# A change to a kernel

A Trainium2 kernel in Tile. Each change is traced through the code before it is run; then its result is given, and at the end why.

## The inputs

From the reference program:

~~~python
D_MODEL = 1024
BATCH = 1
SEQ = 256
DEPTH = 2
GRID_W = 64
CTX_LEN = 256
CHUNK = 64
MIX_W = D_MODEL
N_BRANCH = 3
RET_HEADS = 4
RET_DK = 256
RET_DV = MIX_W // RET_HEADS
MLSTM_HEADS = 4
MLSTM_DK = 128
MLSTM_DV = MIX_W // MLSTM_HEADS
GDN_HEADS = 8
GDN_DK = 128
GDN_DV = MIX_W // GDN_HEADS
CONV_K = 5
D_FF = 4 * D_MODEL
ROPE_BASE = 10000.0
LN_EPS = 1e-5
RMS_EPS = 1e-6
DN_ALPHA = (2 * DEPTH) ** 0.25
DN_BETA = (8 * DEPTH) ** -0.25
RET_WIDTHS = (RET_HEADS * RET_DK, RET_HEADS * RET_DK, MIX_W, MIX_W)
MLSTM_WIDTHS = (MLSTM_HEADS * MLSTM_DK, MLSTM_HEADS * MLSTM_DK, MIX_W, MIX_W, 2 * MLSTM_HEADS, 2 * MLSTM_HEADS)
GDN_QKV_W = 2 * GDN_HEADS * GDN_DK + MIX_W
GDN_WIDTHS = (GDN_QKV_W, MIX_W, 2 * GDN_HEADS, 2 * GDN_HEADS)
GATE_W = N_BRANCH * D_MODEL
GROUP_WIDTHS = (sum(RET_WIDTHS), sum(MLSTM_WIDTHS), sum(GDN_WIDTHS), GATE_W)
IN_DIM = sum(GROUP_WIDTHS)
kernel_name = 'hybrid_ret_mlstm_gdn_prefix_block'
_drawn_inputs = setup_inputs
def setup_inputs(seed: int = 0) -> dict:
    key = jax.random.key(seed)
    ks = jax.random.split(key, 24)
    f32 = jnp.float32
    def nrm(k, shape, scale):
        return jax.random.normal(k, shape, f32) * scale
    ret_h = jnp.arange(RET_HEADS, dtype=f32)
    ret_base = jnp.log(-jnp.log1p(-(2.0 ** (-5.0 - ret_h))))
    dt_init = jnp.exp(jax.random.uniform(ks[12], (DEPTH, 2, GDN_HEADS), f32, np.log(1e-3), np.log(1e-1)))
    return {
        'x': nrm(ks[0], (BATCH, SEQ, D_MODEL), 1.0),
        'c': nrm(ks[1], (BATCH, D_MODEL), 1.0),
        'ctx': nrm(ks[2], (BATCH, CTX_LEN, D_MODEL), 1.0),
        'c_ctx': nrm(ks[3], (D_MODEL,), 1.0),
        'w_ada': nrm(ks[4], (DEPTH, D_MODEL, 6 * D_MODEL), D_MODEL ** -0.5),
        'b_ada': nrm(ks[5], (DEPTH, 6 * D_MODEL), 0.02),
        'w_in': nrm(ks[6], (DEPTH, D_MODEL, IN_DIM), D_MODEL ** -0.5),
        'conv_w': nrm(ks[7], (DEPTH, CONV_K, GDN_QKV_W), CONV_K ** -0.5),
        'ret_decay': ret_base + nrm(ks[8], (DEPTH, 2, RET_HEADS), 0.05),
        'mlstm_i_bias': nrm(ks[9], (DEPTH, 2, MLSTM_HEADS), 0.1),
        'mlstm_f_bias': jnp.linspace(3.0, 6.0, MLSTM_HEADS, dtype=f32) + nrm(ks[10], (DEPTH, 2, MLSTM_HEADS), 0.1),
        'gdn_a_log': jnp.log(jax.random.uniform(ks[11], (DEPTH, 2, GDN_HEADS), f32, 1.0, 16.0)),
        'gdn_dt_bias': dt_init + jnp.log(-jnp.expm1(-dt_init)),
        'mlstm_norm_w': 1.0 + nrm(ks[13], (DEPTH, MIX_W), 0.02),
        'gdn_norm_w': 1.0 + nrm(ks[14], (DEPTH, GDN_DV), 0.02),
        'w_branch': nrm(ks[15], (DEPTH, N_BRANCH, MIX_W, D_MODEL), MIX_W ** -0.5),
        'w_out': nrm(ks[16], (DEPTH, D_MODEL, D_MODEL), D_MODEL ** -0.5 * DN_BETA),
        'ln1_g': 1.0 + nrm(ks[17], (DEPTH, D_MODEL), 0.02),
        'ln1_b': nrm(ks[18], (DEPTH, D_MODEL), 0.02),
        'w_mlp1': nrm(ks[19], (DEPTH, D_MODEL, D_FF), D_MODEL ** -0.5),
        'w_mlp2': nrm(ks[20], (DEPTH, D_FF, D_MODEL), D_FF ** -0.5 * DN_BETA),
        'ln2_g': 1.0 + nrm(ks[21], (DEPTH, D_MODEL), 0.02),
        'ln2_b': nrm(ks[22], (DEPTH, D_MODEL), 0.02),
    }
def setup_inputs(seed=0):
    import zlib
    import numpy as np
    out = dict(_drawn_inputs(seed))
    spreads = {}
    factors = {'mlstm_i_bias': 8.0, 'mlstm_norm_w': 30.277, 'gdn_norm_w': 23.047}
    for name, (base, spread) in spreads.items():
        noise = np.random.default_rng([zlib.crc32(name.encode()), seed]).standard_normal(out[name].shape)
        drawn = base * np.exp(spread * noise) if base else spread * noise
        out[name] = jnp.asarray(drawn.astype(out[name].dtype))
    for name, factor in factors.items():
        out[name] = (out[name] * factor).astype(out[name].dtype)
    return out
~~~

## The kernel

This version passes the check below. Parts that the changes do not touch are left out, as marked.

~~~python
import math
from contextlib import ExitStack, nullcontext
import numpy as np
import concourse.bass as bass
import concourse.tile as tile
from concourse import mybir
F32 = mybir.dt.float32
F32R = mybir.dt.float32r
BF16 = mybir.dt.bfloat16
AF = mybir.ActivationFunctionType
ALU = mybir.AluOpType
DEPTH = 2
D = 1024
L = 512
NT = 4
ALPHA = (2 * DEPTH) ** 0.25
LN_EPS = 1e-5
RMS_EPS = 1e-6
C_RET = 0
C_ML = 4096
C_GDN = 7184
C_GATE = 11312
NEG = -1e30
_INS = ['x', 'c', 'ctx', 'c_ctx', 'w_ada', 'b_ada', 'w_in', 'conv_w', 'ret_decay', 'mlstm_i_bias',
        'mlstm_f_bias', 'gdn_a_log', 'gdn_dt_bias', 'mlstm_norm_w', 'gdn_norm_w', 'w_branch', 'w_out',
        'ln1_g', 'ln1_b', 'w_mlp1', 'w_mlp2', 'ln2_g', 'ln2_b']
def shape_constants():
    import ml_dtypes
    f = np.float32
    k = {}
    i = np.arange(128)
    up = (i[:, None] <= i[None, :]).astype(f)
    misc = np.stack([np.eye(128, dtype=f), up, up.T.copy(), np.ones((128, 128), f)], 1)
    k['misc'] = np.ascontiguousarray(misc)
    b = np.zeros((128, 3, 128), f)
    b[:, 0] = np.eye(128)
    b[:, 1] = np.where(up > 0, 0.0, NEG)
    b[:, 2] = np.where(up.T > 0, 0.0, NEG)
    k['miscb'] = b.astype(ml_dtypes.bfloat16)
    upm, lom = up > 0, up.T > 0
    mm = np.zeros((6, 128, 128), f)
    for li, sz in enumerate((16, 32, 64)):
        blk, pair = i // sz, i // (2 * sz)
        same = blk[:, None] == blk[None, :]
        odd = (blk % 2 == 1)[:, None]
        mm[2 * li] = (pair[:, None] == pair[None, :]) & ~same
        mm[2 * li + 1] = same & np.where(odd, upm, lom)
    k['mmask'] = np.ascontiguousarray(mm.transpose(1, 0, 2)).astype(ml_dtypes.bfloat16)
    u = np.arange(384) - 128
    v = (u[None, :] - i[:, None]).astype(f)
    toep = np.stack([np.maximum(v, 0), np.maximum(-v, 0), 256 + v, 256 - v, (v == 0).astype(f)], 1)
    k['toep'] = np.ascontiguousarray(toep.astype(f))
    fr = (f(10000.0) ** (-np.arange(64, dtype=f) / f(64))).astype(f)
    il = np.arange(256)
    rope = np.zeros((128, 2, 2, 256), f)
    for ax, pos in enumerate((il // 64, il % 64)):
        ang = (pos.astype(f)[None, :] * fr[:, None]).astype(f)
        c, s = np.cos(ang).astype(f), np.sin(ang).astype(f)
        rope[:, ax, 0] = np.concatenate([c, c], 0)
        rope[:, ax, 1] = np.concatenate([s, -s], 0)
    k['rope'] = rope
    sel = np.zeros((4, 32, 4, 2), f)
    for j in range(4):
        sel[j, [0, 2, 4], j, 0] = 1
        sel[j, [1, 3, 4], j, 1] = 1
    k['sel5'] = sel.reshape(128, 8)
    rows = np.zeros((128, 24), f)
    for j in range(24):
        r = j if j < 16 else 48 + j
        rows[r, j] = rows[r + 32, j] = 1
    k['rows'] = rows
    sg = np.zeros((128, 4), f)
    sg[0:16, 0] = 1.0
    sg[32:40, 0] = -1.0
    sg[32:36, 1] = 1.0
    sg[36:40, 2] = 1.0
    sg[:, 3] = -0.5
    k['sgn'] = sg
    return k
class Net:
    def __init__(self, ctx, tc, I, out, K):
        self.tc, self.nc, self.I, self.out, self.K = tc, tc.nc, I, out, K
        self.uid = 0
        P = lambda n, **kw: ctx.enter_context(tc.tile_pool(name=n, bufs=1, **kw))
        self.sb = P("sb")
        self.ps = P("ps", space=bass.MemoryType.PSUM)
        self.dr = P("dr", space=bass.MemoryType.DRAM)
        self.consts()
    BUFS = dict(raw=3, wh=3, wl=3, ci=2, p=16, t=3, b=6, s1=5, s2=3, mg=8, v=3, my=2, vi=4,
                V=2, cR=2, cX=2, cXd=2, cS=4, sm=20)
    def T(self, tag, shape=(128, 512), dt=F32, bufs=None):
        self.uid += 1
        return self.sb.tile(list(shape), dt, name=f"{tag}_{self.uid}", tag=tag,
                            bufs=bufs or self.BUFS.get(tag, 1))
    PB = dict(mm=2, tr=2, gr=2, ch=2)
    def PS(self, tag, shape=(128, 512)):
        self.uid += 1
        return self.ps.tile(list(shape), F32, name=f"ps{tag}_{self.uid}", tag="ps" + tag, bufs=self.PB[tag])
    def act(self, out, in_, func=AF.Identity, scale=1.0, bias=0.0, accum=None):
        if accum is None:
            return self.nc.scalar.activation(out, in_, func, bias=bias, scale=scale)
        else:
            return self.nc.scalar.activation(out, in_, func, bias=bias, scale=scale, accum_out=accum)
    def tt(self, out, a, b, op=ALU.mult, eng=None):
        (eng or self.nc.vector).tensor_tensor(out, a, b, op=op)
    def ts(self, out, a, s1, s2=None, op0=ALU.mult, op1=None, eng=None):
        if op1 is None:
            (eng or self.nc.vector).tensor_scalar(out, a, s1, None, op0=op0)
        else:
            (eng or self.nc.vector).tensor_scalar(out, a, s1, s2, op0=op0, op1=op1)
    def stt(self, out, a, s, b, op0=ALU.mult, op1=ALU.add):
        self.nc.vector.scalar_tensor_tensor(out, a, s, b, op0=op0, op1=op1)
    def tp(self, out, in_, ident=None):
        self.nc.tensor.transpose(out, in_, ident if ident is not None else self.ident)
    def mm(self, out, lhsT, rhs, start=True, stop=True):
        self.nc.tensor.matmul(out, lhsT, rhs, start=start, stop=stop)
    def consts(self):
        nc, K = self.nc, self.K
        m = self.T("kmisc", (128, 4, 128))
        nc.sync.dma_start(m, K['misc'])
        self.ident, self.tri_u, self.tri_l, self.ones = (m[:, j, :] for j in range(4))
        self.sel5 = self.T("ksel", (128, 8))
        nc.sync.dma_start(self.sel5, K['sel5'])
        self.sgn = self.T("ksgn", (128, 4))
        nc.sync.dma_start(self.sgn, K['sgn'])
        self.mhalf = self.sgn[:, 3:4]
        rw = self.T("krw", (128, 24))
        nc.sync.dma_start(rw, K['rows'])
        self.rows = self.T("krows", (128, 24), F32R)
        nc.scalar.copy(self.rows, rw)
        self.tri = [self.tri_u, self.tri_l]
        self.modc = {}
        self.early = 0
    def consts2(self):
        nc, K = self.nc, self.K
        mb = self.T("kmiscb", (128, 3, 128), BF16)
        nc.sync.dma_start(mb, K['miscb'])
        self.identb = mb[:, 0, :]
        self.negm = [mb[:, 1, :], mb[:, 2, :]]
        mk = self.T("kmmask", (128, 6, 128), BF16)
        nc.sync.dma_start(mk, K['mmask'])
        self.mmask = mk
        self.aident = self.T("kaid", (128, 128))
        self.ts(self.aident, self.ident, ALPHA)
        zrow = self.T("p", (128, 512))
        nc.gpsimd.memset(zrow, 0.0)
        self.imgs = []
        for j in range(2):
            im = self.dr.tile([4, 129, 128], F32, name=f"img{j}", tag=f"img{j}", bufs=1)
            nc.sync.dma_start(im[:, 0:128, :].rearrange("u p i -> p u i"), zrow.rearrange("p (u i) -> p u i", u=4))
            self.imgs.append(im)
        self.img_n = 0
    @staticmethod
    def diag(t):
        return bass.AP(tensor=t.tensor, offset=t.offset, ap=[[2064, 32], [128, 16], [1, 16]])
    def rpow(self, out, in_, eps, n):
        self.ts(out, in_, eps, op0=ALU.add)
        e = self.mhalf
        if n > 1:
            e = e.to_broadcast([128, n]) if len(out.shape) == 2 else None
        self.tt(out, out, e, op=ALU.pow, eng=self.nc.gpsimd)
    def split(self, hi, lo, src):
        self.nc.scalar.copy(hi, src)
        self.tt(lo, src, hi.bitcast(F32), op=ALU.subtract)
    def W(self, ap, nk=8):
        n = ap.shape[1]
        raw = self.T("raw", (128, nk, n))
        self.nc.sync.dma_start(raw, ap.rearrange("(k p) n -> p k n", p=128))
        return self.wsplit(raw)
    def wsplit(self, raw):
        hi = self.T("wh", raw.shape, F32R)
        lo = self.T("wl", raw.shape, F32R)
        n = raw.shape[1] // 4 if raw.shape[1] > 2 else 1
        for j in range(raw.shape[1] // n):
            s = slice(j * n, (j + 1) * n)
            self.split(hi[:, s], lo[:, s], raw[:, s])
        return hi, lo
    def mm3(self, ps, w, xs, t0=0, n=L, clear=True):
        hi, lo = w
        xh, xl = xs
# ... lines 181 to 190 left out
    def mm3_all(self, w, xs):
        ps = self.PS("gr" if self.early == 1 else "mm")
        if self.early:
            self.early -= 1
            first = self.whole(self.mm3(ps[:, 0:256], w, xs, 0, 256))
            with self.tc.issue_after(first.ins):
                self.whole(self.mm3(ps[:, 256:], w, xs, 256, 256, clear=False))
        else:
            yield from self.mm3(ps, w, xs)
        return ps
    def projg(self, ap, xs, t0=0, t1=L):
        n = t1 - t0
        w = self.W(ap)
        if n == L:
            return (yield from self.mm3_all(w, xs))
        ps = self.PS("mm")[:, :n]
        yield from self.mm3(ps, w, xs, t0, n)
        return ps
    def proj(self, *a):
        return self.whole(self.projg(*a))
    COL = 1 / 2400
    MM = 128 * 4 * COL
    @staticmethod
    def whole(gen):
        while True:
            try:
                next(gen)
            except StopIteration as e:
                return e.value
    def start(self, gen, delay=0.0):
        th = [self.clk + delay, gen]
        self.threads.append(th)
        return th
    def pump(self):
        i = 0
        while i < len(self.threads):
            th = self.threads[i]
            i += 1
            if th[0] <= self.clk:
                r = next(th[1], None)
                i = 0
                if r is None:
                    self.threads.remove(th)
                else:
                    self.clk += r[0]
                    th[0] = self.clk + r[1]
    def stream(self, gen):
        for c in gen:
            self.clk += c[0] if isinstance(c, tuple) else c
            self.pump()
    def drain_all(self):
        while self.threads:
            self.drain(self.threads[0])
    def drain(self, th):
        while th in self.threads:
            self.clk = max(self.clk, min(x[0] for x in self.threads))
            self.pump()
    def cond(self):
        nc, I = self.nc, self.I
        cr = self.T("sc1", (16, 128))
        nc.sync.dma_start(cr[0:8, :], I['c'].rearrange("o (k p) -> (o k) p", p=128))
        nc.sync.dma_start(cr[8:16, :], I['c_ctx'].rearrange("(k p) -> k p", p=128))
        th = self.T("jk", (16, 128))
        self.act(th, cr, AF.Tanh, scale=0.5)
        self.stt(cr, th, 1.0, cr, op0=ALU.add, op1=ALU.mult)
        self.ts(cr, cr, 0.5)
        ps = self.PS("tr")[:, :16]
        self.tp(ps, cr, self.ident[:16, :16])
        cs = self.T("cs", (128, 16))
        self.nc.vector.tensor_copy(cs, ps)
        c4 = self.T("c4", (128, 8, 4), F32R)
        v = cs.rearrange("p (w k) -> p k w", w=2)
        c4v = c4.rearrange("p k (h w) -> p k h w", h=2)
        nc.scalar.copy(c4v[:, :, 0, :], v)
        self.tt(c4v[:, :, 1, :], v, c4v[:, :, 0, :].bitcast(F32), op=ALU.subtract)
        self.c4 = c4
        c2 = self.T("c2", (128, 8, 2))
        self.nc.vector.tensor_copy(c2, v)
        self.c2 = c2
    def ada(self, l, sec, half=None, exact=False, bank="mm", gap=0.0, tag="raw", after=None):
        nc, I = self.nc, self.I
        if (l, sec) not in self.modc:
# ... lines 273 to 309 left out
    def feed(self, todo, gap):
        for a in todo:
            yield from self.ada(*a, bank="gr", gap=gap)
    def stats(self, src, n, eps=LN_EPS):
        nch = (n + 511) // 512
        st = self.T("sm", (128, nch, 6))
        for j in range(nch):
            self.nc.vector.bn_stats(st[:, j, :], src[:, j * 512:min(n, (j + 1) * 512)])
        mv = self.T("sm", (128, 2))
        self.nc.vector.bn_aggr(mv, st)
        rs = self.T("sm", (128, 1))
        self.rpow(rs, mv[:, 1:2], eps, 1)
        return mv, rs
    def normed(self, src):
        mv, rs = self.stats(src, 1024)
        self.ts(src, src, mv[:, 0:1], rs, op0=ALU.subtract, op1=ALU.mult)
        return src
    def ln_begin(self, l, s_shift, s_scale):
        self.mod = self.modc[l, s_shift], self.modc[l, s_scale]
        nsh = self.T("nsh", (128, 8, 2))
        self.ts(nsh, self.mod[0], -1.0)
        self.mod += (nsh,)
        self.h = [self.T(f"hh{k}", dt=F32R) for k in range(8)], [self.T(f"hl{k}", dt=F32R) for k in range(8)]
    def ln_T(self, xn, pr):
        sh, sc, nsh = self.mod
        hh, hl = self.h
        which = 1 - pr
        c = slice(256 * pr, 256 * pr + 256)
        for k2 in range(4):
            ps = self.PS("tr").rearrange("p (k n) -> p k n", k=2)
            for kk in range(2):
                for ti in range(2):
                    k = 2 * k2 + kk
                    self.tp(ps[:, kk, ti * 128:(ti + 1) * 128], xn[2 * pr + ti][:, k * 128:(k + 1) * 128])
            for kk in range(2):
                k = 2 * k2 + kk
                s, b, nb = (t[:, k, which:which + 1] for t in (sc, sh, nsh))
                self.last_T = self.act(hh[k][:, c], ps[:, kk, :], AF.Identity, scale=s, bias=b)
                tm = self.T("s1", (128, 256))
                if kk == 0:
                    self.ts(tm, ps[:, kk, :], s, b, op0=ALU.mult, op1=ALU.add)
                    self.tt(hl[k][:, c], tm, hh[k][:, c].bitcast(F32), op=ALU.subtract, eng=self.nc.gpsimd)
                else:
                    self.act(tm, hh[k][:, c].bitcast(F32), AF.Identity, bias=nb)
                    self.stt(hl[k][:, c], ps[:, kk, :], s, tm, op0=ALU.mult, op1=ALU.subtract)
            yield 2 * self.MM, 0.3
    def post_begin(self, resid, g, b, tiles):
        nc = self.nc
        self.gbt = []
        for a in (g, b):
            t = self.T("b", (128, 1024))
            nc.sync.dma_start(t, a.partition_broadcast(128))
            self.gbt.append(t)
        self.res = {t: resid(t) for t in tiles}
        self.pn = {}
    def post_half(self, uT, t, hf, last):
        rh = self.res[t][:, hf * 512:(hf + 1) * 512]
        if not hf:
# ... lines 368 to 381 left out
        pss.append(ps)
    def post_norm(self, ts, out, last=False):
        nc = self.nc
        gt, bt = self.gbt
        sm = {t: self.T("sm", (128, 4)) for t in ts}
# ... lines 387 to 410 left out
        for t in ts:
# ... lines 412 to 414 left out
            else:
                self.tt(sm[t][:, 2:3], sm[t][:, 0:1], rs2[t])
                self.act(r, r, AF.Identity, scale=rs2[t], bias=sm[t][:, 2:3])
    def norm_seg(self, uT, pr, hf, out, last=False):
        for t in (2 * pr, 2 * pr + 1):
            self.post_half(uT, t, hf, last)
            yield (8 if last else 2) * self.MM, 0.5
        if hf:
            self.post_norm((2 * pr, 2 * pr + 1), out, last)
            if not last:
                yield 0.0, self.D_LN
                yield from self.ln_T(self.res, pr)
    def small_cols(self, l):
        nc, I = self.nc, self.I
        cw = self.T("sc1", (120, 128))
        nc.sync.dma_start(cw, I['conv_w'][l].rearrange("t (k p) -> (t k) p", p=128))
        pw = self.PS("tr")[:, :120]
        self.tp(pw, cw, self.ident[:120, :120])
        self.cw = self.T("cw", (128, 5, 24))
        self.ts(self.cw, pw.rearrange("p (t k) -> p t k", t=5), 0.5)
        nw = self.T("sc1", (9, 128))
        nc.sync.dma_start(nw[0:8, :], I['mlstm_norm_w'][l].rearrange("(k p) -> k p", p=128))
        nc.sync.dma_start(nw[8:9, :], I['gdn_norm_w'][l:l + 1, :])
        pn = self.PS("tr")[:, :9]
        self.tp(pn, nw, self.ident[:9, :9])
        self.nw = self.T("nw", (128, 9))
        self.ts(self.nw, pn, 0.5)
        lg = self.T("lg", (128, 8))
        nc.sync.dma_start(lg, I['ret_decay'][l].rearrange("d h -> (d h)").partition_broadcast(128))
        self.act(lg, lg, AF.Exp)
        self.ts(lg, lg, -1.0)
        self.lg = lg
    def small_proj(self, l):
        nc, I = self.nc, self.I
        w = I['w_in'][l]
        raw = self.T("raw", (128, 8, 128))
        nc.gpsimd.memset(raw, 0.0)
        wv = lambda c, n: w[:, c:c + n].rearrange("(k p) n -> p k n", p=128)
        nc.sync.dma_start(raw[:, :, 0:16], wv(C_GDN + 4112, 16))
        nc.sync.dma_start(raw[:, :, 32:40], wv(C_ML + 3080, 8))
        nc.sync.dma_start(raw[:, :, 64:72], wv(C_ML + 3072, 8))
        nc.sync.dma_start(raw[:, :, 96:112], wv(C_GDN + 4096, 16))
        self.clk += 8 * 1536 * self.COL
        return self.whole(self.mm3_all(self.wsplit(raw), self.h))
    def small(self, l, ps):
        nc, I = self.nc, self.I
# ... lines 461 to 471 left out
        R = lambda: self.T("p", (128, 512))
# ... lines 473 to 477 left out
        self.ts(u[q], t[q], 1.0, op0=ALU.add)
# ... lines 479 to 483 left out
        self.tt(xs[q], xs[q], t[q], op=ALU.subtract)
# ... lines 485 to 493 left out
        for w_, (rows, src) in enumerate(((slice(0, 16), xs), (slice(96, 112), bt))):
            pg = self.PS("tr")[:, :64].rearrange("p (c n) -> p c n", c=4)
            for c in range(4):
                self.tp(pg[:, c, :], src[rows, c * 128:(c + 1) * 128], self.ident[rows, rows])
            nc.vector.tensor_copy(gb[:, w_], pg)
        self.gtok, self.btok = gb[:, 0], gb[:, 1]
        yield 0.9, 0.8
        pc = self.PS("tr")[:, :128].rearrange("p (w c n) -> p w c n", w=2, c=4)
        for d in range(2):
            hs = slice(8 * d, 8 * d + 8)
            self.mm(pc[:, 0, :, hs], self.tri[d], self.gtok[:, :, hs])
        self.mm(pc[:, 1], self.ones, self.gtok)
        yield 1.3, 0.3
        rw = self.T("rw", (128, 512), F32R)
        nc.gpsimd.memset(rw.bitcast(F32), 0.0)
        z = self.T("gz", (128, 2, 4, 16))
        nc.gpsimd.memset(z, 0.0)
        pr_ = self.PS("tr")
        for d in range(2):
            hs = slice(8 * d, 8 * d + 8)
            nc.vector.tensor_copy(z[:, d, :, hs], self.gtok[:, :, hs])
        for c in range(4):
            for d in range(2):
                self.mm(pr_[0:16, c * 128:(c + 1) * 128], z[:, d, c, :], self.tri[d], start=(d == 0), stop=(d == 1))
        yield 8 * self.MM, 0.3
        nc.scalar.copy(rw[0:16], pr_[0:16])
        self.tt(rw[32:48], pr_[0:16], rw[0:16].bitcast(F32), op=ALU.subtract)
        self.rw = rw
        gs = self.T("gs", (128, 5, 4, 16))
        self.ngc, self.negc, self.egc, self.egl, self.edl = (gs[:, j] for j in range(5))
        self.ts(self.ngc, pc[:, 0], -1.0)
        self.act(self.egc, pc[:, 0], AF.Exp)
        self.act(self.egl, pc[:, 1], AF.Exp)
        self.tt(self.edl, pc[:, 1], self.ngc, op=ALU.add)
        self.act(self.edl, self.edl, AF.Exp)
        self.ts(self.negc, self.egc, -1.0)
        lf = xs
# ... lines 531 to 536 left out
        s1, s2 = self.sgn[m, 1:2], self.sgn[m, 2:3]
# ... lines 538 to 540 left out
        self.tt(a[m], ir[m], Bf[m], op=ALU.subtract)
# ... lines 542 to 547 left out
        self.tt(Bf[m], Bf[m], Mf[m], op=ALU.add)
        self.act(Bf[m], Bf[m], AF.Exp, scale=-1.0)
        yield 0.0, self.D_SM[1]
        pa = self.PS("tr")[:, :64].rearrange("p (w c n) -> p w c n", w=2, c=4)
        for c in range(4):
            self.tp(pa[:, 0, c, :], a[m, c * 128:(c + 1) * 128], self.ident[m, 32:40])
            self.tp(pa[:, 1, c, :], Bf[m, c * 128:(c + 1) * 128], self.ident[m, 32:40])
        ae = self.T("ae", (128, 2, 4, 8))
        nc.vector.tensor_copy(ae, pa)
        self.atok, self.emm = ae[:, 0], ae[:, 1]
        m2 = slice(64, 72)
        self.ts(u[m2], Mf[m], -1.0)
        nc.scalar.copy(rw[m2], u[m2])
        self.tt(rw[96:104], u[m2], rw[m2].bitcast(F32), op=ALU.subtract)
        yield 0.9, 0.0
    def row(self, j):
        return self.rows[:, j:j + 1].to_broadcast([128, 128])
    def gdn_proj(self, l, h, S):
        nc = self.nc
        w = self.I['w_in'][l]
        for j, nm in ((1, "k"), (2, "v"), (0, "q")):
            c0 = C_GDN + j * 1024 + h * 128
            t0 = 256 if (l == 1 and nm == "q") else 0
            sg = range(1 if t0 else 0, 2)
            ps = yield from self.projg(w[:, c0:c0 + 128], self.h, t0)
            ci = self.T("ci", (128, 2, 260))
            s0 = sg[0]
            ns = len(sg)
            nc.gpsimd.memset(ci[:, :, 0:2], 0.0)
            nc.gpsimd.memset(ci[:, :, 258:260], 0.0)
            nc.scalar.copy(ci[:, s0:, 2:258], ps.rearrange("p (s n) -> p s n", s=ns))
            o = self.T("p")
            ov = o.rearrange("p (s n) -> p s n", s=2)[:, s0:, :]
            tl = j * 8 + h
            cw = lambda tap: self.cw[:, tap, tl:tl + 1]
            self.act(ov, ci[:, s0:, 0:256], AF.Copy, scale=cw(0))
            for tap in range(1, 5):
                self.stt(ov, ci[:, s0:, tap:tap + 256], cw(tap), ov)
            th = self.T("s1")[:, t0:]
            self.act(th, o[:, t0:], AF.Tanh)
            self.stt(o[:, t0:], th, 1.0, o[:, t0:], op0=ALU.add, op1=ALU.mult)
            S[nm] = o
        S["g"] = yield from self.silu2(w[:, C_GDN + 3072 + h * 128:C_GDN + 3072 + (h + 1) * 128], S["q"])
    def gtile(self, q=None):
        if self.t0 and q is not None:
            return q[:, 0:self.t0]
        return self.T("p")[:, self.t0:]
    def silu2(self, ap, q):
        ps = yield from self.projg(ap, self.h, self.t0)
        g = self.gtile(q)
        self.act(g, ps, AF.Tanh, scale=0.5)
        self.stt(g, g, 1.0, ps, op0=ALU.add, op1=ALU.mult)
        return g
    def gdn_mid(self, l, h, S):
        nc = self.nc
        kc = list(range(4))
        qc = kc if l == 0 else [2, 3]
        q0 = qc[0]
        cs = lambda c: slice(c * 128, (c + 1) * 128)
        ss = self.T("ss", (128, 2, 4), bufs=2)
        if l == 1:
            nc.gpsimd.memset(ss, 1.0)
        jk = self.T("jk", (128, 128), bufs=1)
        psk = self.PS("tr").rearrange("p (c n) -> p c n", c=4)
        for c in kc:
            self.tp(psk[:, c, :], S["k"][:, cs(c)])
        kt = self.T("mg", (128, 4, 128))
        nc.scalar.copy(kt, psk)
        for c in kc:
            self.act(jk, kt[:, c, :], AF.Square, accum=ss[:, 0, c:c + 1])
        yield 2 * self.MM, 1.0
        psq = self.PS("tr").rearrange("p (c n) -> p c n", c=4)
        for c in qc:
# ... lines 621 to 625 left out
        self.ts(ss, ss, RMS_EPS, op0=ALU.add)
# ... lines 627 to 642 left out
        yield 2 * self.MM, 1.0
        kk = self.PS("gr").rearrange("p (c n) -> p c n", c=4)
        qk = self.PS("gr").rearrange("p (c n) -> p c n", c=4)
        for c in kc:
            self.mm(kk[:, c, :], S["k"][:, cs(c)], S["k"][:, cs(c)])
            if c in qc:
                self.mm(qk[:, c, :], S["k"][:, cs(c)], S["q"][:, cs(c)])
        yield 8 * self.MM, 0.5
        N = self.T("mg", (128, 4, 128))
        at = self.T("b", (128, 8, 128))
        des = []
        for d in range(2):
            rb = self.PS("ch").rearrange("p (c n) -> p c n", c=4)
            self.mm(rb, self.identb, self.negm[d].unsqueeze(1).to_broadcast([128, 4, 128]), start=True, stop=False)
            self.mm(rb, self.row(8 * d + h), self.rw.rearrange("p (c n) -> p c n", c=4), start=False)
            de = self.T("s2", (128, 4, 128))
            des.append(de)
            for c in kc:
                self.act(de[:, c, :], rb[:, c, :], AF.Exp, bias=self.ngc[:, c, 8 * d + h:8 * d + h + 1])
            self.tt(at[:, 4 * d + q0:4 * d + 4, :], qk[:, q0:, :], de[:, q0:, :])
            for c in kc:
                if d == 0:
                    self.act(de[:, c, :], de[:, c, :], AF.Copy, scale=bs[:, 0, 0, c:c + 1])
                else:
                    self.stt(de[:, c, :], de[:, c, :], bs[:, 0, 1, c:c + 1], des[0][:, c, :])
            yield 2 * self.MM, 1.5
        self.tt(N, kk, de)
        S.update(kt=kt, vt=vt, N=N, at=at, rs=rs, bs=bs)
    def gdn_inv(self, l, h, S):
        nc = self.nc
        nd = self.dr.tile([4, 129, 128], F32, name=f"nd{l}_{h}", tag="nd", bufs=2)
        nc.sync.dma_start(nd[:, 0:128, :].rearrange("u p i -> p u i"), S["N"])
        tr = lambda t: t.rearrange("p a b -> p b a")
        B = lambda n=64: self.T("vi", (n, 16, 16))
        U, a, Y, tm = B(), B(), B(), B()
        nc.sync.dma_start(U[0:32], self.diag(nd))
        nc.sync.dma_start(a[32:64], self.diag(nd))
        eng = nc.vector
        eng.tensor_copy(U[32:64], tr(a[32:64]))
        nc.gpsimd.memset(Y, 0.0)
        nc.gpsimd.memset(bass.AP(tensor=Y.tensor, offset=Y.offset, ap=[list(Y.ap[0]), [17, 16]]), 1.0)
        for s in range(15, 0, -1):
            n = 16 - s
            tv = tm[:, 0:s, 0:n]
            eng.tensor_tensor(tv, U[:, 0:s, s:s + 1].to_broadcast([64, s, n]),
                              Y[:, s:s + 1, s:16].to_broadcast([64, s, n]), op=ALU.mult)
            eng.tensor_tensor(Y[:, 0:s, s:16], Y[:, 0:s, s:16], tv, op=ALU.subtract)
        X = B(32)
        eng.tensor_copy(X, tr(Y[32:64]))
        eng.tensor_tensor(X, X, Y[0:32], op=ALU.add)
        nc.gpsimd.memset(bass.AP(tensor=X.tensor, offset=X.offset, ap=[list(X.ap[0]), [17, 16]]), 1.0)
        im = self.imgs[self.img_n % 2]
        self.img_n += 1
        nc.sync.dma_start(self.diag(im), X)
        S["M"] = self.T("my", (128, 4, 128))
        nc.sync.dma_start(S["M"], im[:, 0:128, :].rearrange("u p i -> p u i"))
        yield 0.0, self.delays["INV"]
    def gdn_merge(self, l, h, S):
        N, M = S["N"], S["M"]
        V = lambda: self.T("v", (128, 4, 128))
        bc = lambda m: m.unsqueeze(1).to_broadcast([128, 4, 128])
        ps = lambda: self.PS("tr").rearrange("p (c n) -> p c n", c=4)
        for lv in range(3):
            Q, Z, Y = V(), V(), V()
# ... lines 707 to 734 left out
    def gdn_chain(self, l, h, S):
        nc = self.nc
        cs = lambda c: slice(c * 128, (c + 1) * 128)
# ... lines 738 to 743 left out
        for step in range(4):
            ds = [(d, order[d][step]) for d in range(2)]
            PX = lambda: self.PS("ch").rearrange("p (w d n) -> p w d n", w=2, d=2)
# ... lines 747 to 802 left out
    def gdn_out(self, l, h, S):
        nc = self.nc
        t0 = self.t0
# ... lines 806 to 809 left out
        jk = self.T("jk", (128, 128), bufs=1)
# ... lines 811 to 815 left out
        s2 = self.T("sv2", (128, 4), bufs=2)
# ... lines 817 to 827 left out
        yield 2 * self.MM, 0.0
    def gate_out(self, b, k, ps, g, add1=False):
        t0 = self.t0
        yf = self.T("s2")
        if add1:
            self.stt(yf[:, t0:], g, 1.0, ps[:, t0:], op0=ALU.add, op1=ALU.mult)
        else:
            self.tt(yf[:, t0:], ps[:, t0:], g)
        self.nc.sync.dma_start(self.yd[b, k][:, t0:], yf[:, t0:])
    def load_y(self, b):
        t0 = self.t0
# ... lines 839 to 855 left out
    def copy_proj(self, ap, t0=0, scale=None):
        ps = yield from self.projg(ap, self.h, t0)
        o = self.T("p")
        if scale is None:
            self.nc.scalar.copy(o[:, t0:], ps)
        else:
            self.act(o[:, t0:], ps, AF.Copy, scale=scale)
        return o
# ... lines 864 to 876 left out
    def vtok(self, ap, ones=False):
        V = self.T("V", (128, 4, 257 if ones else 256))
# ... lines 879 to 882 left out
        for hf in range(2):
            ps = self.PS("mm").rearrange("p (c n) -> p c n", c=2)
            for ci in range(2):
                c = slice((2 * hf + ci) * 128, (2 * hf + ci + 1) * 128)
                for k in range(8):
                    hi, lo = (w[:, k % 4, :] for w in ws[k // 4])
                    self.mm(ps[:, ci, :], xh[k][:, c], hi, start=(k == 0), stop=False)
                    self.mm(ps[:, ci, :], xh[k][:, c], lo, start=False, stop=False)
                    self.mm(ps[:, ci, :], xl[k][:, c], hi, start=False, stop=(k == 7))
                    yield 768 * self.COL
            self.nc.scalar.copy(V[:, 2 * hf:2 * hf + 2, 0:256], ps)
        return V
    def ml_scan(self, l, h, S):
        nc = self.nc
        t0 = self.t0
        V = S["V"]
        q, k = S["q"], S["k"]
        cs = lambda c: slice(c * 128, (c + 1) * 128)
        ST = []
        for j in range(4):
            i0 = t0 if j < 2 else 256
            ps = self.PS("tr")
            self.mm(ps[:, i0:], k[:, cs(j)], q[:, i0:])
            if j < 3:
                s = self.T("t", (128, 512))
            o_ = i0 if j < 2 else 256 * (j - 2)
            nc.scalar.copy(s[:, o_:o_ + 512 - i0], ps[:, i0:])
            ST.append((s, o_ - i0))
            yield (512 - i0) * 4 * self.COL, 0.3
        o = S["o"] = self.T("b", (128, 4, 256))
        for d in range(2):
            dh = 4 * d + h
            nm = self.PS("ch")
            self.mm(nm[:, t0:], self.row(16 + dh), self.rw[:, t0:])
            yield 0.2, 0.3
            for seg in range(t0 // 256, 2):
                a, b = 2 * seg, 2 * seg + 1
                first, second = (a, b) if d == 0 else (b, a)
                js = [(0, [a, b]), (1, [a, b])] if seg else []
                js += [(first, [a, b]), (second, [second])]
                O = [self.PS("gr") for _ in range(2)]
                for n_, (j, it) in enumerate(js):
                    if j // 2 == seg:
                        nc.tensor.matmul(nm[:, cs(j)], self.identb, self.negm[d], start=False, stop=True,
                                         skip_group_check=True)
                    r = slice(it[0] * 128, it[-1] * 128 + 128)
                    n = r.stop - r.start
                    E = self.T("s2", (128, 256))[:, :n]
                    W = self.T("s2", (128, 256))[:, :n]
                    self.act(E, nm[:, r], AF.Exp, bias=self.atok[:, j, dh:dh + 1])
                    s, o_ = ST[j]
                    self.tt(W, E, s[:, r.start + o_:r.stop + o_])
                    yield 0.1, self.delays["E"]
                    for x, i in enumerate(it):
                        self.mm(O[i - a][:, 0:257], W[:, x * 128:(x + 1) * 128], V[:, j, :],
                                start=(n_ == 0), stop=(n_ == len(js) - (2 if i == first else 1)))
                    yield len(it) * 257 * 4 * self.COL, 0.0
                r = self.T("mr", (128, 2), bufs=2)
                for x in range(2):
                    self.act(r[:, x:x + 1], O[x][:, 256:257], AF.Abs)
                self.tt(r, r, self.emm[:, a:a + 2, dh], op=ALU.max)
                nc.vector.reciprocal(r, r)
                for x in range(2):
# ... lines 946 to 948 left out
                    else:
                        self.stt(dst, src, r[:, x:x + 1], dst)
    def head_ln(self, o, it):
        st = self.T("hst", (128, 4, 6), bufs=2)
        mv = self.T("hmv", (128, 4, 2), bufs=2)
        for i in it:
            self.nc.vector.bn_stats(st[:, i, :], o[:, i, :])
            self.nc.vector.bn_aggr(mv[:, i, :], st[:, i, :])
        rs = self.T("hrs", (128, 4), bufs=2)
        q = slice(it[0], 4)
        self.ts(rs[:, q], mv[:, q, 1], LN_EPS, op0=ALU.add)
        self.tt(rs[:, q], rs[:, q], self.mhalf.to_broadcast([128, len(it)]), op=ALU.pow, eng=self.nc.gpsimd)
        for i in it:
            self.ts(o[:, i, :], o[:, i, :], mv[:, i, 0:1], rs[:, i:i + 1], op0=ALU.subtract, op1=ALU.mult)
    def head_T(self, b, h, o, g, it, add1):
        for j in range(2):
            ps = self.PS("tr")
            for i in it:
                self.tp(ps[:, i * 128:(i + 1) * 128], o[:, i, j * 128:(j + 1) * 128])
            k = 2 * h + j
            self.gate_out(b, k, ps, g[j], add1)
    def ml_out(self, l, h, S):
        it = list(range(self.t0 // 128, 4))
        self.head_ln(S["o"], it)
        yield 0.0, self.delays["OUT"]
        self.head_T(1, h, S["o"], S["g"], it, True)
        yield 4 * self.MM, 0.0
    def rope(self, ps, ax, o, t0, scale):
        rp = self.ropet
        if t0 == 0:
            self.act(o[:, 0:256], ps[:, 0:256], AF.Copy, scale=scale)
        x = ps[:, 256 - t0:512 - t0]
        tm = self.T("s1", (128, 256))
        self.stt(tm[0:64], x[64:128], scale, rp[64:128, ax, 1, :], op0=ALU.mult, op1=ALU.mult)
        self.stt(tm[64:128], x[0:64], scale, rp[0:64, ax, 1, :], op0=ALU.mult, op1=ALU.mult)
        self.stt(o[:, 256:], x, scale, rp[:, ax, 0, :], op0=ALU.mult, op1=ALU.mult)
        self.tt(o[:, 256:], o[:, 256:], tm, op=ALU.add)
    def ret_begin(self, l):
        nc = self.nc
        rp = self.T("b", (128, 2, 2, 256))
        nc.sync.dma_start(rp, self.K['rope'])
        self.ropet = rp
    def ret_proj(self, l, h, S):
        w = self.I['w_in'][l]
        for nm, base, t0, sc in (("q", 0, self.t0, 1.0), ("k", 1024, 0, 1.0 / 16)):
# ... lines 994 to 1005 left out
    def ret_scan(self, l, h, S):
        nc = self.nc
        t0 = self.t0
        it = list(range(t0 // 128, 4))
        cs = lambda c: slice(c * 128, (c + 1) * 128)
        lf, lb = self.lg[:, h:h + 1], self.lg[:, 4 + h:5 + h]
        ds = self.T("b", (128, 2, 384))
        def tab(j):
            t = self.T("s2", (128, 384))
            nc.sync.dma_start(t, self.K['toep'][:, j, :])
            return t
# ... lines 1017 to 1024 left out
        V = S["V"]
        O = [self.PS("gr").rearrange("p (c n) -> p c n", c=2) if a >= it[0] // 2 else None for a in range(2)]
        for j in range(4):
# ... lines 1028 to 1032 left out
            W = self.T("s2", (128, 512))
# ... lines 1034 to 1051 left out
    def ret_out(self, l, h, S):
        it = list(range(self.t0 // 128, 4))
        self.head_ln(S["o"], it)
        yield 0.0, self.delays["OUT"]
        self.head_T(0, h, S["o"], S["g"], it, False)
        yield 4 * self.MM, 0.0
    def mtile(self, f, tag):
        if not self.t0:
            return self.T(tag)
        if f % 2 == 0:
            self.mpair = self.T(tag)
        return self.mpair[:, 256 * (f % 2):256 * (f % 2) + 256]
    def branch(self, l, order, b):
        t0 = self.t0
        n = L - t0
        def gate(f):
            c0 = C_GATE + b * 1024 + f * 128
            ps = yield from self.projg(self.I['w_in'][l][:, c0:c0 + 128], self.h, t0)
            t = self.T("s1")
            self.act(t[:, t0:], ps, AF.Tanh, scale=0.5)
            return t
# ... lines 1073 to 1090 left out
    @staticmethod
    def seg(mc, f, a):
        w = 1 - a // 256
        return mc[:, f, w:w + 1]
    def out_proj(self, l, done):
        t0 = self.t0
# ... lines 1097 to 1114 left out
        t0 = self.t0
# ... lines 1116 to 1147 left out
    def run(self):
        nc, I = self.nc, self.I
        def load(t):
            r = self.T("b", (128, 1024))
            src = I['ctx'][0] if t < 2 else I['x'][0]
            nc.sync.dma_start(r, src[(t % 2) * 128:(t % 2 + 1) * 128, :])
            return r
# ... lines 1155 to 1162 left out
        xd = [self.dr.tile([512, 1024], F32, name=f"xd{j}", tag=f"xd{j}", bufs=1) for j in range(2 * DEPTH - 1)]
        def spilled(j):
            def f(t):
                r = self.T("b", (128, 1024))
                nc.sync.dma_start(r, xd[j][t * 128:(t + 1) * 128, :])
                return r
            return f
# ... lines 1170 to 1173 left out
        for l in range(DEPTH):
# ... lines 1175 to 1182 left out
            self.yd = {(b, k): self.dr.tile([128, 512], F32, name=f"yd{l}_{b}_{k}", tag=f"yd{b}_{k}", bufs=1)
# ... lines 1184 to 1188 left out
            self.drain_all()
            self.early = 0 if last else 3
            for a in self.FX[2 * l]:
                self.whole(self.ada(*a, exact=True, bank="ch", after=self.last_T))
            if not last:
                self.small_cols(l + 1)
                feed = self.start(self.feed(self.FEED, self.GAP[1]))
            def begin():
                if not last:
                    self.drain(feed)
                    self.ln_begin(l + 1, 0, 1)
                self.post_begin(spilled(2 * l), I['ln2_g'][l], I['ln2_b'][l], tiles)
            def done(pr, hf, acc):
                self.start(self.norm_seg(acc, pr, hf, self.out[0] if last else xd[2 * l + 1], last), 0.5)
            self.stream(self.mlp(l, begin, done))
            self.drain_all()
            for a in self.FX[2 * l + 1]:
                self.whole(self.ada(*a, exact=True, bank="ch", after=self.last_T))
    FEED = [(0,5,0),(1,0),(1,1),(1,2,0),(1,3),(1,4)]
    FX = [(0,5,1)],[(1,2,1)],[(1,5)],[]
    XL = ((),(0,1),(2,3),())
    XE = (1,1,1,1)
    ITEMS = ('grgrgrgrgmgmgmgm', 'grgrgrgrgmgmgmgm')
    BORDER = ((0, 2, 1), (0, 2, 1))
    def mixers(self, l, sm):
# ... lines 1214 to 1217 left out
        proj = {"g": self.gdn_proj, "m": self.ml_proj, "r": self.ret_proj}
        def item(ty, it, S):
            for f, wait in stages[ty]:
                if wait:
                    yield 0.0, wait
                yield from f(l, it, S)
        cnt = {"g": 0, "r": 0, "m": 0}
        live = []
        for ty in self.ITEMS[l]:
# ... lines 1227 to 1230 left out
            S = {}
# ... lines 1232 to 1247 left out
    DELAYS = [dict(zip("INV Z W1 MY R X S OUT E W".split(), d)) for d in ((30,1.1,1.1,1.1,.7,.8,.7,6,1.3,1.0),)*2]
    D_LN = 6
    D_SM = (8,6)
    GAP = (8,4.5)
    LIVE = 2
def build(nc, tc, I, out, K):
    with ExitStack() as ctx:
        Net(ctx, tc, I, out, K).run()
def kernel(**inputs):
# ... lines 1257 to 1259 left out
    arrays, I, K = {}, {}, {}
    for name in _INS:
        a = np.ascontiguousarray(inputs[name])
        arrays[f"in_{name}_dram"] = a
        I[name] = nc.dram_tensor(f"in_{name}_dram", a.shape, mybir.dt.from_np(a.dtype), kind="ExternalInput").ap()
    for name, a in shape_constants().items():
        arrays[f"const_{name}_dram"] = a
        K[name] = nc.dram_tensor(f"const_{name}_dram", a.shape, mybir.dt.from_np(a.dtype), kind="ExternalInput").ap()
    out = nc.dram_tensor("out_0_dram", (1, 256, 1024), F32, kind="ExternalOutput").ap()
# ... lines 1269 to 1273 left out
~~~

## The check

Each version is built for the chip and then run in the instruction-level simulator with its race detector on. The run must end, and the outputs must be finite and agree with the reference within bounds. A version can fail by a data race, a semaphore race, a deadlock, NaN or inf, wrong values, a read of memory that it has not written, or a refusal by the build. The simulator fills memory that was never written with NaN and refuses most reads of bytes that still belong to an earlier tile. Tile gives a tile its slot at its first write; tiles of one tag take their slots in the order in which the code first writes them, while other ready work may be reordered; a deadlock over slots is found when the kernel is built.

## Change 1, to the kernel above

~~~diff
--- before.py
+++ after.py
@@ -32,11 +32,9 @@
     up = (i[:, None] <= i[None, :]).astype(f)
     misc = np.stack([np.eye(128, dtype=f), up, up.T.copy(), np.ones((128, 128), f)], 1)
     k['misc'] = np.ascontiguousarray(misc)
-    b = np.zeros((128, 3, 128), f)
-    b[:, 0] = np.eye(128)
-    b[:, 1] = np.where(up > 0, 0.0, NEG)
-    b[:, 2] = np.where(up.T > 0, 0.0, NEG)
-    k['miscb'] = b.astype(ml_dtypes.bfloat16)
+    neg = [np.where(t > 0, 0.0, NEG).astype(f) for t in (up, up.T)]
+    k['negm'] = np.ascontiguousarray(np.stack(neg, 1)).astype(ml_dtypes.bfloat16)
+    k['gmask'] = np.ascontiguousarray(np.stack([np.tile(m, (1, 4)) for m in neg], 0))
     upm, lom = up > 0, up.T > 0
     mm = np.zeros((6, 128, 128), f)
     for li, sz in enumerate((16, 32, 64)):
@@ -64,11 +62,6 @@
         sel[j, [0, 2, 4], j, 0] = 1
         sel[j, [1, 3, 4], j, 1] = 1
     k['sel5'] = sel.reshape(128, 8)
-    rows = np.zeros((128, 24), f)
-    for j in range(24):
-        r = j if j < 16 else 48 + j
-        rows[r, j] = rows[r + 32, j] = 1
-    k['rows'] = rows
     sg = np.zeros((128, 4), f)
     sg[0:16, 0] = 1.0
     sg[32:40, 0] = -1.0
@@ -87,7 +80,7 @@
         self.dr = P("dr", space=bass.MemoryType.DRAM)
         self.consts()
     BUFS = dict(raw=3, wh=3, wl=3, ci=2, p=16, t=3, b=6, s1=5, s2=3, mg=8, v=3, my=2, vi=4,
-                V=2, cR=2, cX=2, cXd=2, cS=4, sm=20)
+                V=2, cR=2, cX=2, cXd=2, cS=4, sm=18, rb=2)
     def T(self, tag, shape=(128, 512), dt=F32, bufs=None):
         self.uid += 1
         return self.sb.tile(list(shape), dt, name=f"{tag}_{self.uid}", tag=tag,
@@ -124,24 +117,17 @@
         self.sgn = self.T("ksgn", (128, 4))
         nc.sync.dma_start(self.sgn, K['sgn'])
         self.mhalf = self.sgn[:, 3:4]
-        rw = self.T("krw", (128, 24))
-        nc.sync.dma_start(rw, K['rows'])
-        self.rows = self.T("krows", (128, 24), F32R)
-        nc.scalar.copy(self.rows, rw)
         self.tri = [self.tri_u, self.tri_l]
         self.modc = {}
         self.early = 0
     def consts2(self):
         nc, K = self.nc, self.K
-        mb = self.T("kmiscb", (128, 3, 128), BF16)
-        nc.sync.dma_start(mb, K['miscb'])
-        self.identb = mb[:, 0, :]
-        self.negm = [mb[:, 1, :], mb[:, 2, :]]
+        mb = self.T("kmiscb", (128, 2, 128), BF16)
+        nc.sync.dma_start(mb, K['negm'])
+        self.negm = [mb[:, 0, :], mb[:, 1, :]]
         mk = self.T("kmmask", (128, 6, 128), BF16)
         nc.sync.dma_start(mk, K['mmask'])
         self.mmask = mk
-        self.aident = self.T("kaid", (128, 128))
-        self.ts(self.aident, self.ident, ALPHA)
         zrow = self.T("p", (128, 512))
         nc.gpsimd.memset(zrow, 0.0)
         self.imgs = []
@@ -247,7 +233,7 @@
             self.pump()
     def cond(self):
         nc, I = self.nc, self.I
-        cr = self.T("sc1", (16, 128))
+        cr = self.T("jk", (16, 128))
         nc.sync.dma_start(cr[0:8, :], I['c'].rearrange("o (k p) -> (o k) p", p=128))
         nc.sync.dma_start(cr[8:16, :], I['c_ctx'].rearrange("(k p) -> k p", p=128))
         th = self.T("jk", (16, 128))
@@ -426,13 +412,13 @@
                 yield from self.ln_T(self.res, pr)
     def small_cols(self, l):
         nc, I = self.nc, self.I
-        cw = self.T("sc1", (120, 128))
+        cw = self.T("jk", (120, 128))
         nc.sync.dma_start(cw, I['conv_w'][l].rearrange("t (k p) -> (t k) p", p=128))
         pw = self.PS("tr")[:, :120]
         self.tp(pw, cw, self.ident[:120, :120])
         self.cw = self.T("cw", (128, 5, 24))
         self.ts(self.cw, pw.rearrange("p (t k) -> p t k", t=5), 0.5)
-        nw = self.T("sc1", (9, 128))
+        nw = self.T("jk", (9, 128))
         nc.sync.dma_start(nw[0:8, :], I['mlstm_norm_w'][l].rearrange("(k p) -> k p", p=128))
         nc.sync.dma_start(nw[8:9, :], I['gdn_norm_w'][l:l + 1, :])
         pn = self.PS("tr")[:, :9]
@@ -504,9 +490,9 @@
             self.mm(pc[:, 0, :, hs], self.tri[d], self.gtok[:, :, hs])
         self.mm(pc[:, 1], self.ones, self.gtok)
         yield 1.3, 0.3
-        rw = self.T("rw", (128, 512), F32R)
-        nc.gpsimd.memset(rw.bitcast(F32), 0.0)
-        z = self.T("gz", (128, 2, 4, 16))
+        self.grow = self.dr.tile([16, 512], F32, name=f"grow{l}", tag=f"grow{l}", bufs=1)
+        self.mrow = self.dr.tile([8, 512], F32, name=f"mrow{l}", tag=f"mrow{l}", bufs=1)
+        z = self.T("cX", (128, 2, 4, 16))
         nc.gpsimd.memset(z, 0.0)
         pr_ = self.PS("tr")
         for d in range(2):
@@ -516,9 +502,9 @@
             for d in range(2):
                 self.mm(pr_[0:16, c * 128:(c + 1) * 128], z[:, d, c, :], self.tri[d], start=(d == 0), stop=(d == 1))
         yield 8 * self.MM, 0.3
-        nc.scalar.copy(rw[0:16], pr_[0:16])
-        self.tt(rw[32:48], pr_[0:16], rw[0:16].bitcast(F32), op=ALU.subtract)
-        self.rw = rw
+        gr = R()
+        nc.scalar.copy(gr[0:16], pr_[0:16])
+        nc.sync.dma_start(self.grow, gr[0:16])
         gs = self.T("gs", (128, 5, 4, 16))
         self.ngc, self.negc, self.egc, self.egl, self.edl = (gs[:, j] for j in range(5))
         self.ts(self.ngc, pc[:, 0], -1.0)
@@ -557,11 +543,16 @@
         self.atok, self.emm = ae[:, 0], ae[:, 1]
         m2 = slice(64, 72)
         self.ts(u[m2], Mf[m], -1.0)
-        nc.scalar.copy(rw[m2], u[m2])
-        self.tt(rw[96:104], u[m2], rw[m2].bitcast(F32), op=ALU.subtract)
+        nc.sync.dma_start(self.mrow, u[m2])
         yield 0.9, 0.0
-    def row(self, j):
-        return self.rows[:, j:j + 1].to_broadcast([128, 128])
+    def spread(self, row, mask=None):
+        t = self.T("p" if mask is None else "rb")
+        if mask is None:
+            self.nc.sync.dma_start(t, row.partition_broadcast(128))
+        else:
+            self.nc.sync.dma_start(t, mask)
+            self.nc.gpsimd.dma_start(t, row.partition_broadcast(128), accum_op=ALU.add)
+        return t
     def gdn_proj(self, l, h, S):
         nc = self.nc
         w = self.I['w_in'][l]
@@ -604,6 +595,7 @@
         qc = kc if l == 0 else [2, 3]
         q0 = qc[0]
         cs = lambda c: slice(c * 128, (c + 1) * 128)
+        rbs = [self.spread(self.grow[8 * d + h, :], self.K['gmask'][d]) for d in range(2)]
         ss = self.T("ss", (128, 2, 4), bufs=2)
         if l == 1:
             nc.gpsimd.memset(ss, 1.0)
@@ -652,10 +644,8 @@
         at = self.T("b", (128, 8, 128))
         des = []
         for d in range(2):
-            rb = self.PS("ch").rearrange("p (c n) -> p c n", c=4)
-            self.mm(rb, self.identb, self.negm[d].unsqueeze(1).to_broadcast([128, 4, 128]), start=True, stop=False)
-            self.mm(rb, self.row(8 * d + h), self.rw.rearrange("p (c n) -> p c n", c=4), start=False)
-            de = self.T("s2", (128, 4, 128))
+            rb = rbs[d].rearrange("p (c n) -> p c n", c=4)
+            de = rb
             des.append(de)
             for c in kc:
                 self.act(de[:, c, :], rb[:, c, :], AF.Exp, bias=self.ngc[:, c, 8 * d + h:8 * d + h + 1])
@@ -665,7 +655,7 @@
                     self.act(de[:, c, :], de[:, c, :], AF.Copy, scale=bs[:, 0, 0, c:c + 1])
                 else:
                     self.stt(de[:, c, :], de[:, c, :], bs[:, 0, 1, c:c + 1], des[0][:, c, :])
-            yield 2 * self.MM, 1.5
+            yield 0.0, 1.5
         self.tt(N, kk, de)
         S.update(kt=kt, vt=vt, N=N, at=at, rs=rs, bs=bs)
     def gdn_inv(self, l, h, S):
@@ -898,6 +888,7 @@
         V = S["V"]
         q, k = S["q"], S["k"]
         cs = lambda c: slice(c * 128, (c + 1) * 128)
+        nm = self.spread(self.mrow[h, :])
         ST = []
         for j in range(4):
             i0 = t0 if j < 2 else 256
@@ -912,9 +903,9 @@
         o = S["o"] = self.T("b", (128, 4, 256))
         for d in range(2):
             dh = 4 * d + h
-            nm = self.PS("ch")
-            self.mm(nm[:, t0:], self.row(16 + dh), self.rw[:, t0:])
-            yield 0.2, 0.3
+            if d:
+                nm = self.spread(self.mrow[4 + h, :])
+                yield 0.0, 5.0
             for seg in range(t0 // 256, 2):
                 a, b = 2 * seg, 2 * seg + 1
                 first, second = (a, b) if d == 0 else (b, a)
@@ -922,14 +913,21 @@
                 js += [(first, [a, b]), (second, [second])]
                 O = [self.PS("gr") for _ in range(2)]
                 for n_, (j, it) in enumerate(js):
-                    if j // 2 == seg:
-                        nc.tensor.matmul(nm[:, cs(j)], self.identb, self.negm[d], start=False, stop=True,
-                                         skip_group_check=True)
                     r = slice(it[0] * 128, it[-1] * 128 + 128)
                     n = r.stop - r.start
                     E = self.T("s2", (128, 256))[:, :n]
                     W = self.T("s2", (128, 256))[:, :n]
-                    self.act(E, nm[:, r], AF.Exp, bias=self.atok[:, j, dh:dh + 1])
+                    at_ = self.atok[:, j, dh:dh + 1]
+                    if j // 2 == seg:
+                        for x, i in enumerate(it):
+                            Ex = E[:, x * 128:(x + 1) * 128]
+                            if i == j:
+                                self.tt(Ex, nm[:, cs(i)], self.negm[d], op=ALU.add)
+                                self.act(Ex, Ex, AF.Exp, bias=at_)
+                            else:
+                                self.act(Ex, nm[:, cs(i)], AF.Exp, bias=at_)
+                    else:
+                        self.act(E, nm[:, r], AF.Exp, bias=at_)
                     s, o_ = ST[j]
                     self.tt(W, E, s[:, r.start + o_:r.stop + o_])
                     yield 0.1, self.delays["E"]
@@ -1194,7 +1192,10 @@
                 self.small_cols(l + 1)
                 feed = self.start(self.feed(self.FEED, self.GAP[1]))
             def begin():
-                if not last:
+                if last:
+                    self.aident = self.T("cR", (128, 128))
+                    self.ts(self.aident, self.ident, ALPHA)
+                else:
                     self.drain(feed)
                     self.ln_begin(l + 1, 0, 1)
                 self.post_begin(spilled(2 * l), I['ln2_g'][l], I['ln2_b'][l], tiles)
~~~

### Trace

1. Hunks in order.
- `shape_constants`: `miscb` and `rows` go; `negm` (128,2,128) bf16 and `gmask` (2,128,512) F32 come.
- `BUFS`: `sm` 20 to 18, new `rb=2`.
- `consts`: `krw`, `krows` and `self.rows` go.
- `consts2`: `kmiscb` shrinks to two planes; `identb` and the `kaid` tile go.
- `cond`: `cr` moves from tag `sc1` to tag `jk`.
- `small_cols`: `cw` and `nw` move from `sc1` to `jk`.
- `small`: SBUF `rw` becomes DRAM tiles `grow` [16,512] and `mrow` [8,512]; `z` moves from `gz` to `cX`; new `gr` in tag `p`.
- `row` becomes `spread`: a broadcast DMA, with an accumulating form.
- `gdn_mid`: `rbs` loaded at the top into `rb`; `de` aliases it; one `s2` tile and the `ch` bank go.
- `ml_scan`: `nm` moves from PSUM `ch` to SBUF `p`; the mask is added by VectorE.
- `run`: `aident` is made in `begin` when `last`, in tag `cR`.

2. Constants. `neg` holds two (128,128) arrays; `np.stack(neg, 1)` gives (128,2,128), matching the `kmiscb` tile. `np.tile(m, (1, 4))` gives (128,512), so `K['gmask'][d]` matches `rb`'s (128,512). `kernel` declares every key that `shape_constants` returns, so both names reach `K`. Shapes agree.

3. Space, since `rb` adds 2 × 2048 = 4096 bytes per partition. Removed: `sc1` 512, `rw` 2048, `gz` 512, `krw` 96, `krows` 96, one `kmiscb` plane 256, `kaid` 512. Two `sm` slots of at least 48 bytes (the (128,2,6) tile of `stats`) add 96 or more. The removed sum is 4128, so there is no net growth, provided that `cX` and `cR` tiles are already at least 512 bytes; their main users are in left-out lines of `gdn_chain`. No fault shown.

4. `cond`. The lines after the change are:
`cr = self.T("jk", (16, 128))`, two DMAs into `cr`, `th = self.T("jk", (16, 128))`, `self.act(th, cr, AF.Tanh, scale=0.5)`, `self.stt(cr, th, 1.0, cr, op0=ALU.add, op1=ALU.mult)`, `self.ts(cr, cr, 0.5)`, `self.tp(ps, cr, ...)`.
How many slots has `jk`? `T` passes `bufs=bufs or self.BUFS.get(tag, 1)`. The dict lists raw, wh, wl, ci, p, t, b, s1, s2, mg, v, my, vi, V, cR, cX, cXd, cS, sm and rb. There is no `jk`, and neither call gives `bufs`, so the count is 1. The later printed uses in `gdn_mid` and `gdn_out` say `bufs=1` as well.

5. The slot by hand.
- The first DMA `cr[0:8, :]` is `cr`'s first write, and `cr` takes the only `jk` slot. The second DMA fills rows 8 to 15 of the same tile.
- The Tanh ACTIVATE is `th`'s first write. It needs a `jk` slot, so it needs `cr` released.
- `cr` is released only after all its accessors: the Tanh, the `stt`, the `ts` and the transpose.
- The `stt` reads `th`, so it must follow the Tanh.
The Tanh therefore needs a release that follows the Tanh and the `stt`, which itself follows the Tanh. That is a closed cycle.

6. Can any reordering break it? If `th` were written first, it would still have to read `cr`, which must already hold its data; and tiles of one tag are first written in code order, `cr` before `th`. Both tiles are live at once in the `stt`, so one slot cannot serve both. In the version before, `cr` held the `sc1` slot and `th` the `jk` slot, so the two lived side by side. The removed tag was what kept them apart. The cycle needs neither data values nor timing.

7. Is `cond` reached? The call is in left-out lines, but `cond` is the printed function that sets `self.c4` and `self.c2` from the inputs `c` and `c_ctx`, and the modulation in `modc` has to come from them. The whole body of `cond` is printed.

8. `small_cols` with one `jk` slot. `cw` is loaded, transposed into `pw`, and has no reader after `self.tp(pw, cw, ...)`; the next reads are of PSUM `pw`. Only then is `nw` first written. `nw` waits for that transpose and nothing more, so no cycle arises here.

9. `grow` and `mrow`. Who writes them before they are read? `nc.sync.dma_start(self.grow, gr[0:16])` follows `nc.scalar.copy(gr[0:16], pr_[0:16])`, and covers all 16 rows. `u[m2]` is rows 64 to 71, eight rows, into all of `mrow`. The old `row(16 + dh)` selected r = 48 + 16 + dh = 64 + dh, which is now `mrow[dh]`: `mrow[h, :]` for d = 0 and `mrow[4 + h, :]` for d = 1. For the GDN rows, j = 8d + h is `grow[8 * d + h, :]`. The indices agree.

10. `spread` with a mask. The plain load goes on the sync queue; the accumulating DMA goes on gpsimd. The Trainium skill's DMA page says that per-element accumulate is for GpSimd DMAs only, and that an accumulate must wait for the earlier DMA's semaphore on the same bytes. Both write the tile `t`, and Tile draws the write-after-write wait. The destination names each element once; the broadcast is on the source, which may repeat. Legal as written.

11. `gdn_mid`: `de = rb`, and the Exp works in place, column c by column c, with the same input and output range. `des[0]` is still live when d = 1 reads it, and `rb=2` holds both tiles. `at` reads `de` before the `beta` scaling overwrites it. The last reader in the printed lines is `self.tt(N, kk, de)`. Two slots suffice for one head; overlap between two heads depends on left-out lines of `mixers`.

12. `ml_scan`: for i == j the mask add writes `Ex`, then the Exp runs in place; otherwise Exp reads `nm` directly. With d = 0, seg 0 and first = 0, `it` = [0, 1]: x = 0 masked, x = 1 plain, so all of `E[:, :256]` is written before `W` reads it. For `second`, `it` has one element and n = 128. `nm` is F32 in SBUF, `negm` bf16 in SBUF; both start at partition 0. No unwritten column.

13. `aident` in `cR` is written in `begin` when `last`. Its reader is in a left-out line, so an earlier use cannot be ruled in or out; the printed `norm_seg` does give `last` a longer matmul time. No fault rests on this.

14. Weighing. The one fault established is in `cond`: two simultaneously live tiles share the single `jk` slot. It holds on every schedule, comes near the start of the program, and is met while the slots are being assigned, before any simulated access. The remaining printed changes closed without a fault. The forecast is a slot deadlock found at build, with `th`'s first write waiting for a release of `cr` that can only come after `th` has been used.

Verdict before the run: it deadlocks (chance of passing: 3 in 100).

### Result

The version deadlocked.

~~~text
DeadlockException: Deadlock detected!
Tile t_61_236 (needed by I-237, InstMemset from kernel.py::265) is waiting for a slot of tag 't' of pool 'sb' (bufs=3); all of that tag's slots are held by t_11_86, t_30_143, t_50_201.
Tile ci_152_726 (needed by I-727, InstMemset from kernel.py::567) is waiting for a slot of tag 'ci' of pool 'sb' (bufs=2); all of that tag's slots are held by ci_131_573, ci_138_647.
Tile prow_2882_16020 (needed by I-16021, InstMemset from kernel.py::448) is waiting for a slot of tag 'prow' of pool 'sb' (bufs=1); all of that tag's slots are held by prow_145_679.
Tile jk_5_72 (needed by I-73, InstActivation from kernel.py::94) is waiting for a slot of tag 'jk' of pool 'sb' (bufs=1); all of that tag's slots are held by jk_4_69.
Tile p_52_205 (needed by I-206, InstDMACopy from kernel.py::272) is waiting for a slot of tag 'p' of pool 'sb' (bufs=16); all of that tag's slots are held by p_13_90, p_14_93, p_15_96, p_16_99, p_17_102, p_18_105, p_19_108, p_20_111, p_32_147, p_33_150, p_34_153, p_35_156, p_36_159, p_37_162, p_38_165, p_39_168.
Tile wh_142_662 (needed by I-664, InstTensorCopy from kernel.py::149) is waiting for a slot of tag 'wh' of pool 'sb' (bufs=3); all of that tag's slots are held by wh_124_429, wh_128_514, wh_135_588.
Tile raw_193_946 (needed by I-947, InstDMACopy from kernel.py::154) is waiting for a slot of tag 'raw' of pool 'sb' (bufs=3); all of that tag's slots are held by raw_141_660, raw_155_739, raw_174_852.
Tile s2_254_1415 (needed by I-1416, InstDMACopy from kernel.py::1013) is waiting for a slot of tag 's2' of pool 'sb' (bufs=3); all of that tag's slots are held by s2_251_1405, s2_252_1408, s2_253_1412.
Tile rb_357_1857 (needed by I-1858, InstDMACopy from kernel.py::553) is waiting for a slot of tag 'rb' of pool 'sb' (bufs=2); all of that tag's slots are held by rb_178_874, rb_179_877.
[cut]
~~~

## Trying a fix

Step 5 found this fault: the message's `jk_5_72`, whose first write is the ACTIVATE I-73, is `th`, and `jk_4_69`, which holds the only `jk` slot, is `cr`. The repair can give `cr` a slot in another tag; `s1` has five. The message is cut.

~~~diff
--- before.py
+++ after.py
@@ -234,5 +234,5 @@
     def cond(self):
         nc, I = self.nc, self.I
-        cr = self.T("jk", (16, 128))
+        cr = self.T("s1", (16, 128))
         nc.sync.dma_start(cr[0:8, :], I['c'].rearrange("o (k p) -> (o k) p", p=128))
         nc.sync.dma_start(cr[8:16, :], I['c_ctx'].rearrange("(k p) -> k p", p=128))
~~~

`cr` and `th` now sit in different tags, so the Tanh can take the `jk` slot while `cr` is live. The printed `s1` tiles are up to 2048 bytes, so the 512 bytes of `cr` add no space, and its slot is free after the transpose. The risk left is a fault that the early deadlock hid: pressure on `rb` or `p` when heads overlap, or the reader of `aident` in left-out lines. Chance of passing: 77 in 100.

The patched version passed the check.

The run confirms that with `cr` in `s1` and `th` in `jk` the build gets past the slot assignment, and that the outputs agree with the reference; the patched version was not run on a chip. The patch cures the fault and keeps the whole change, `sc1` still gone. It gives up one of five `s1` slots until the transpose in `cond`. No run tested the other hunks one by one.

## Why change 1 failed

The rule is that a tile gets its slot at first write and gives it up after its last accessor, so two tiles that one instruction needs live cannot share a single slot. The first half comes from the check's description, the second from Tile's release rule. Before the change `cr` sat in `sc1`, apart from `th`. The other tags listed in the message likely stall downstream of this, since `c4` and `c2` come from `cr`.

On a chip. The build stops while the instructions are being ordered, so no program exists and nothing reaches a chip.

The trace in hindsight. Steps 4 and 5 decided it, and step 6 rightly rules out reordering. Step 3's sum recounts to 4032 plus 96, that is 4128, against 4096 for `rb`; its proviso about `cX` and `cR` sizes rested on left-out lines. Step 7 (the call of `cond`), step 11 (overlap of two heads) and step 13 (the reader of `aident`) did too. The patched version keeps `rb=2`, the `jk` tiles in `small_cols` and `aident` in `cR`, so those doubts are settled for the check. The trace named no second fault, and the run showed none.

To carry over. When a tile is moved to another tag to save space, count that tag's slots, then look for an instruction that uses one tile of the tag and either makes the first write of a later tile of that tag or has to follow that write. With one slot that is a cycle on every schedule.
